# A change to a kernel

A Trainium2 kernel in raw Bass. Each change is traced through the code before it is run; then its result is given, and at the end why.

## The inputs

From the reference program:

~~~python
D_MODEL = 1024
BATCH = 1
SEQ = 256
DEPTH = 2
MEM_LEN = 256
EPS = 1e-6
CONV_A_WIDTH = D_MODEL // 2
CONV_A_KERNEL = 31
DIL_PATTERNS = ((128, 1), (512, 4), (2048, 16))
DIL_GROUPS = len(DIL_PATTERNS)
DIL_HEADS = 4
DIL_HEAD_DIM = 64
DIL_WIDTH = DIL_GROUPS * DIL_HEADS * DIL_HEAD_DIM
DIL_OUT = DIL_HEADS * DIL_HEAD_DIM
BLOCK = 128
SC_WIDTH = D_MODEL // 2
SC_KERNEL = 3
N_BRANCH = 3
OFF_A = 0
OFF_Q = OFF_A + 2 * CONV_A_WIDTH
OFF_K = OFF_Q + DIL_WIDTH
OFF_V = OFF_K + DIL_WIDTH
OFF_CB = OFF_V + DIL_WIDTH
OFF_CC = OFF_CB + SC_WIDTH
OFF_CH = OFF_CC + SC_WIDTH
OFF_G = OFF_CH + SC_WIDTH
N_IN = OFF_G + N_BRANCH * D_MODEL
XATTN_HEADS = 4
XATTN_HEAD_DIM = D_MODEL // XATTN_HEADS
D_FF = ((8 * D_MODEL // 3 + 255) // 256) * 256
N_EXPERTS = 8
TOP_K = 2
MOE_FF = 7 * D_MODEL // 2
N_DENSE = (DEPTH + 1) // 2
N_MOE = DEPTH // 2
kernel_name = "hybrid_conv_dilated_shortconv_moe_block"
_drawn_inputs = setup_inputs
def setup_inputs(seed: int = 0) -> dict:
    key = jax.random.key(seed)
    ks = iter(jax.random.split(key, 40))
    def nrm(shape, scale):
        return jax.random.normal(next(ks), shape, jnp.float32) * scale
    def gain(shape):
        return 1.0 + nrm(shape, 0.02)
    L = DEPTH
    return {
        "x": nrm((BATCH, SEQ, D_MODEL), 1.0),
        "mem": nrm((BATCH, MEM_LEN, D_MODEL), 1.0),
        "norm_mix_g": gain((L, D_MODEL)),
        "w_in": nrm((L, D_MODEL, N_IN), D_MODEL ** -0.5),
        "b_in": nrm((L, N_IN), 0.02),
        "a_conv_w": nrm((L, CONV_A_KERNEL, CONV_A_WIDTH), CONV_A_KERNEL ** -0.5),
        "a_conv_b": nrm((L, CONV_A_WIDTH), 0.02),
        "a_ln_g": gain((L, CONV_A_WIDTH)),
        "a_ln_b": nrm((L, CONV_A_WIDTH), 0.02),
        "a_w_out": nrm((L, CONV_A_WIDTH, D_MODEL), CONV_A_WIDTH ** -0.5),
        "b_w_out": nrm((L, DIL_OUT, D_MODEL), DIL_OUT ** -0.5),
        "c_conv_w": nrm((L, SC_KERNEL, SC_WIDTH), SC_KERNEL ** -0.5),
        "c_w_out": nrm((L, SC_WIDTH, D_MODEL), SC_WIDTH ** -0.5),
        "w_o": nrm((L, D_MODEL, D_MODEL), D_MODEL ** -0.5),
        "norm_x_g": gain((L, D_MODEL)),
        "norm_mem_g": gain((L, D_MODEL)),
        "xq_w": nrm((L, D_MODEL, D_MODEL), D_MODEL ** -0.5),
        "xk_w": nrm((L, D_MODEL, D_MODEL), D_MODEL ** -0.5),
        "xv_w": nrm((L, D_MODEL, D_MODEL), D_MODEL ** -0.5),
        "xo_w": nrm((L, D_MODEL, D_MODEL), D_MODEL ** -0.5),
        "norm_ffn_g": gain((L, D_MODEL)),
        "ffn_w1": nrm((N_DENSE, D_MODEL, D_FF), D_MODEL ** -0.5),
        "ffn_w3": nrm((N_DENSE, D_MODEL, D_FF), D_MODEL ** -0.5),
        "ffn_w2": nrm((N_DENSE, D_FF, D_MODEL), D_FF ** -0.5),
        "moe_router": nrm((N_MOE, D_MODEL, N_EXPERTS), D_MODEL ** -0.5),
        "moe_w1": nrm((N_MOE, N_EXPERTS, D_MODEL, MOE_FF), D_MODEL ** -0.5),
        "moe_w3": nrm((N_MOE, N_EXPERTS, D_MODEL, MOE_FF), D_MODEL ** -0.5),
        "moe_w2": nrm((N_MOE, N_EXPERTS, MOE_FF, D_MODEL), MOE_FF ** -0.5),
        "final_g": gain((D_MODEL,)),
    }
def setup_inputs(seed=0):
    import zlib
    import numpy as np
    out = dict(_drawn_inputs(seed))
    spreads = {}
    factors = {'a_ln_b': 2.807,
     'norm_x_g': 5.042,
     'norm_mem_g': 4.225,
     'final_g': 7.495,
     'norm_ffn_g': 3.41}
    for name, (base, spread) in spreads.items():
        noise = np.random.default_rng([zlib.crc32(name.encode()), seed]).standard_normal(out[name].shape)
        drawn = base * np.exp(spread * noise) if base else spread * noise
        out[name] = __import__('jax').numpy.asarray(drawn.astype(out[name].dtype))
    for name, factor in factors.items():
        out[name] = (out[name] * factor).astype(out[name].dtype)
    return out
~~~

## The kernel

This version passes the check below. Parts that the changes do not touch are left out, as marked.

~~~python
import concourse.bass as bass
from concourse import mybir
from contextlib import ExitStack
F32 = mybir.dt.float32
F32R = mybir.dt.float32r
BF16 = mybir.dt.bfloat16
U32 = mybir.dt.uint32
I32 = mybir.dt.int32
ALU = mybir.AluOpType
ACT = mybir.ActivationFunctionType
AX = mybir.AxisListType
P = 128
D = 1024
S = 256
DB = D // P
TB = S // P
# ... lines 17 to 21 left out
GROUPS, HEADS, DH = 3, 4, 64
# ... lines 23 to 25 left out
NE, EFF = 8, 3584
FSTEPS = EFF // 512
SLOTS = 128
RAW, SPLIT = 6, 3
# ... lines 30 to 38 left out
AT = {what: c for c, what in enumerate(PLAN)}
IN_BLOCK = {"aval": 0, "agate": 2, "q": 4, "k": 7, "v": 10, "cb": 13, "cc": 15, "ch": 17, "ga": 19, "gb": 23, "gc": 27}
C_FFN = len(PLAN)
HEAD_AT = [10, 13, 16, 19]
OT_AT = 23
CONV_C_AT = {17: (0, 1), 20: (2, 3)}
C_AT = 21
LN_AT = (29, 31)
# ... lines 47 to 53 stand in the diff
EXTRA = MOE + NE * PER_E - EXTRAS
SUMMED = (1, 2, 4, 5)
G_MIX, G_X, G_MEM, G_FFN, A_CB, A_LG, A_LB, C_CW = 0, 16, 32, 48, 64, 72, 80, 88
def trunk(nc, x, mem, norm_mix_g, b_in, a_conv_w, a_conv_b, a_ln_g, a_ln_b, c_conv_w, norm_x_g, norm_mem_g,
          norm_ffn_g, moe_router, final_g, stream, out):
    with ExitStack() as ctx:
        def sb(name, shape, dt=F32):
            return ctx.enter_context(nc.sbuf_tensor(name, shape, dt))
        def sem(name):
            return ctx.enter_context(nc.semaphore(name))
        raw = sb("raw", [P, RAW, CW])
# ... lines 65 to 68 left out
        xT = sb("xT", [P, DB, S])
# ... lines 70 to 72 left out
        ident = sb("ident", [P, P])
# ... lines 74 to 78 left out
        bank = [ctx.enter_context(nc.psum_tensor(f"bank{i}", [P, 512], F32)) for i in range(8)]
        def u(at, *shape):
            size = 1
            for s_ in shape:
                size *= s_
            ap = U[:, at:at + size]
            if len(shape) == 2:
                return ap.rearrange("p (a b) -> p a b", a=shape[0])
            if len(shape) == 3:
                return ap.rearrange("p (a b c) -> p a b c", a=shape[0], b=shape[1])
            return ap
# ... lines 90 to 114 left out
        vx = u(8192, TB, D)
        probx = u(10240, XH * TB, S)
        pTx = u(12288, XH * TB, S)
        m_hi, m_lo = v(0, DB, S), v(2048, DB, S)
# ... lines 119 to 121 left out
        zeros = zerosf.bitcast(BF16)
        htok = u(4096, TB, D)
        sel = u(6144, TB, NE, SLOTS)
        wsel = u(8448, TB, NE, SLOTS)
# ... lines 126 to 138 stand in the diff
        iota8 = rt[:, 616:624]
        cntu = sb("cntu", [P, 1], U32)
        eT_hi, eT_lo = v(0, 512), v(512, 512)
        he_hi, he_lo = v(2048, D), v(3072, D)
        xin = u(4096, TB, D)
        min_ = memhat[:].rearrange("p a b -> p (a b)").rearrange("p (t d) -> p t d", t=TB)
        msq = u(9856, DB, S)
        prow = u(8192, 4, P)
        dist = U[:, 8704:8960].bitcast(I32)
        rest = U[:, 8960:9216].bitcast(I32)
        ban = u(9216, 2, S)
# ... lines 150 to 155 stand in the diff
        hi_ready = sem("hi_ready")
        lo_ready = sem("lo_ready")
        w_used = sem("w_used")
        in_par, in_x, in_mem, in_vb, in_rt = (sem(s_) for s_ in ("in_par", "in_x", "in_mem", "in_vb", "in_rt"))
        const = sem("const")
        rt_const = sem("rt_const")
# ... lines 162 to 182 left out
        ln_xc, ln_sq, ln_rt, ln_y = (sem(s_) for s_ in ("ln_xc", "ln_sq", "ln_rt", "ln_y"))
        a_f, a_hi_s, a_lo_s = sem("a_f"), sem("a_hi_s"), sem("a_lo_s")
        sc_done, mx_ready, pr_ready, pt_done, pT_ready, pv_done, o_ready = (
            sem(s_) for s_ in ("sc_done", "mx_ready", "pr_ready", "pt_done", "pT_ready", "pv_done", "o_ready"))
        oT_done, o_hi_s, o_lo_s = sem("oT_done"), sem("o_hi_s"), sem("o_lo_s")
        mg_hi_s, mg_lo_s = sem("mg_hi_s"), sem("mg_lo_s")
        xs_done, xm_ready, xp_ready, xn_ready, xpt_done, xpT_ready, xpv_done, xo_hi_s, xo_lo_s = (
            sem(s_) for s_ in ("xs_done", "xm_ready", "xp_ready", "xn_ready", "xpt_done", "xpT_ready",
# ... lines 191 to 194 left out
        rl_done, ht_done, ht_ready, rl_ready, re_ready, route = (
            sem(s_) for s_ in ("rl_done", "ht_done", "ht_ready", "rl_ready", "re_ready", "route"))
        mk_ready, cnt_done, count_ready, sel0_ready, sel_ready, wt_done, wt_ready = (
            sem(s_) for s_ in ("mk_ready", "cnt_done", "count_ready", "sel0_ready", "sel_ready", "wt_done", "wt_ready"))
        ga_done, he_hi_s, he_lo_s, e_silu, e_g, e_tr, e_hi, e_lo, y_ev, y_sc, y_add = (
# ... lines 200 to 205 stand in the diff
            sem(s_) for s_ in ("fo_done", "fo_sq", "fo_ms", "fo_rt", "fo_ready", "out_sent"))
        dve_own = sem("dve_own")
        round_own = sem("round_own")
        block = ctx.enter_context(nc.Block())
# ... lines 210 to 216 left out
        def landed(n):
            if EXTRA <= n < EXTRA + EXTRAS:
                return extra[n - EXTRA], w_extra[n - EXTRA], 16
            at, times = slot(n, int(n > EXTRA))
# ... lines 221 to 225 left out
        def taken(n):
# ... lines 227 to 230 left out
            mine = by_vector(n)
# ... lines 232 to 237 left out
        def _(sp):
            def load(at, src, wait=None, words=CW):
                if wait is not None:
                    sp.wait_ge(lo_ready, wait)
                sp.dma_start(raw[:, at, 0:words], src[:, 0:words]).then_inc(w_raw[at], 16)
# ... lines 243 to 247 left out
            for lay in range(LAYERS):
                b = BASE[lay]
                for c, (what, i) in enumerate(PLAN):
                    n = b + c
                    if c == RAW:
# ... lines 253 to 257 left out
                        sp.dma_start(vbias, b_in[lay:lay + 1, 2560:3328].to_broadcast([P, 768])).then_inc(in_vb, 16)
# ... lines 259 to 268 left out
            def experts(r):
                first = MOE + NE * PER_E * r
                def fetch(e, c):
# ... lines 272 to 277 left out
                    else:
                        at, _ = slot(first + c, r)
# ... lines 280 to 314 left out
            sp.dma_start(gfin, final_g.rearrange("(a d) -> a d", a=1).to_broadcast([P, D])).then_inc(in_fin, 16)
# ... lines 316 to 322 left out
        def _(gp):
            gp.memset(small[:, 32:33], EPS).then_inc(const, 1)
            gp.memset(ident[:], 0.0).then_inc(const, 1)
            gp.memset(ones[:], 1.0 / D).then_inc(const, 1)
            gp.iota(dist, pattern=[[-1, S]], base=P, channel_multiplier=1).then_inc(const, 1)
            gp.wait_ge(const, 4)
            gp.affine_select(out=ident[:], in_=ident[:], compare_op=ALU.not_equal, fill=1.0, base=0,
                             pattern=[[-1, P]], channel_multiplier=1).then_inc(const, 1)
            for lay in range(LAYERS):
                b = BASE[lay]
                if lay:
                    gp.wait_ge(h_lo_s, 16)
                else:
                    gp.wait_ge(tr_done, 5)
                gp.memset(apad[:, :, 0:KA - 1], 0.0).then_inc(pads, 1)
                gp.memset(cpad[:, :, 0:KC - 1], 0.0).then_inc(pads, 1)
                if lay == 0:
                    for k in range(4):
                        gp.wait_ge(msq_ready, k + 1)
                        gp.tensor_tensor(msq[:, 2 * k, :], msq[:, 2 * k, :], msq[:, 2 * k + 1, :], ALU.add).then_inc(msq_sum, 1)
                for branch, (out_, gate) in enumerate((("cout", "gc"), ("bout", "gb"), ("aout", "ga"))):
                    for i in range(4):
                        later = max(AT[out_, i // 2], AT[gate, i])
                        s_, val = taken(b + later)
                        gp.wait_ge(s_, val)
                        yb, mb, gb = Y[:, 2 * i:2 * i + 2, :], merged[:, 2 * i:2 * i + 2, :], sg[:, i % 2, :, :]
                        if branch == 0:
                            gp.tensor_tensor(mb, mb, yb, ALU.mult).then_inc(gated, 1)
                        else:
                            gp.tensor_tensor(yb, gb, yb, ALU.mult).then_inc(product, 1)
                            gp.wait_ge(product, 8 * lay + 4 * (branch - 1) + i + 1)
                            gp.tensor_tensor(mb, mb, yb, ALU.add).then_inc(gated, 1)
                for q in (3 * lay + 1, 3 * lay + 2):
                    sums = 5 * SUMMED.index(q)
                    for pair in range(3):
                        gp.wait_ge(sq_ready, 4 * q + pair + 1)
                        gp.tensor_tensor(sq[:, 2 * pair, :], sq[:, 2 * pair, :], sq[:, 2 * pair + 1, :], ALU.add)\
                          .then_inc(sq_sum, 1)
                        if pair:
                            gp.wait_ge(sq_sum, sums + 2 * pair)
                            gp.tensor_tensor(sq[:, 0, :], sq[:, 0, :], sq[:, 2 * pair, :], ALU.add).then_inc(sq_sum, 1)
            gp.wait_ge(hf_ready, 24)
            gp.iota(iota, pattern=[[1, P]], base=0, channel_multiplier=0,
                    allow_small_or_imprecise_dtypes=True).then_inc(rt_const, 1)
            gp.iota(iota8, pattern=[[1, NE]], base=0, channel_multiplier=0,
                    allow_small_or_imprecise_dtypes=True).then_inc(rt_const, 1)
            gp.memset(allone, 1.0).then_inc(rt_const, 1)
# ... lines 370 to 377 stand in the diff
                act.wait_ge(arrived, value)
                if used is not None:
                    act.wait_ge(w_used, used)
                act.activation(whi[:, n % SPLIT, 0:words], src[:, 0:words], ACT.Copy).then_inc(hi_ready, 1)
            def split(n):
                split_at(*landed(n), n, n - SPLIT + 1 if n >= SPLIT else None, used_words(n))
# ... lines 384 to 394 left out
            def norm_hi(q):
                for pair in range(4):
                    act.wait_ge(hf_ready, 4 * q + pair + 1)
                    act.activation(h_hl[:, 0, 2 * pair:2 * pair + 2, :], hf[:, 2 * pair:2 * pair + 2, :],
                                   ACT.Copy).then_inc(h_hi_s, 1)
# ... lines 400 to 403 left out
            for at, src in ((G_MIX, norm_mix_g), (G_X, norm_x_g), (G_MEM, norm_mem_g), (G_FFN, norm_ffn_g),
                            (A_CB, a_conv_b), (A_LG, a_ln_g), (A_LB, a_ln_b)):
                m = src.shape[0] * src.shape[1] // P
                act.dma_start(prow[at:at + m, 3, :], src.rearrange("l (c p) -> (l c) p", p=P)).then_inc(in_par, 16)
# ... lines 408 to 415 left out
            act.activation(par[:, 3, 0:112], bank[0][:, 384:496], ACT.Copy).then_inc(par_ready, 1)
# ... lines 417 to 437 left out
            def head_pT(lay, h):
# ... lines 439 to 441 left out
                act.activation(pT1[:, 2, :], bank[6][:, 0:256], ACT.Copy).then_inc(pT_ready, 1)
            def post(n):
# ... lines 444 to 471 left out
                elif what in ("xk", "xq", "xv"):
# ... lines 473 to 475 left out
                    act.activation(dst, src, ACT.Copy).then_inc(out_act, 1)
# ... lines 477 to 480 left out
                if n == 0:
                    act.wait_ge(tr_done, 9)
                    for k in range(4):
                        act.activation(memhat[:, 2 * k:2 * k + 2, :], bank[4 + k][:].rearrange("p (a b) -> p a b", a=2),
                                       ACT.Copy).then_inc(mT_ready, 1)
# ... lines 486 to 492 left out
                if c == C_AT:
                    act.wait_ge(c_f, lay + 1)
                    act.activation(c_hi, cacc, ACT.Copy).then_inc(c_hi_s, 1)
# ... lines 496 to 498 left out
                if c == LN_AT[1]:
# ... lines 500 to 503 left out
                    for k in range(AB):
                        ins = act.activation(asq[:, k, :], aacc[:, k, :], ACT.Silu,
                                             scale=par[:, 3, A_LG + 4 * lay + k:A_LG + 4 * lay + k + 1],
# ... lines 507 to 509 left out
                    act.activation(a_hi, asq, ACT.Copy).then_inc(a_hi_s, 1)
# ... lines 511 to 516 left out
                if c == OT_AT:
                    act.wait_ge(oT_done, lay + 1)
                    act.activation(o_hi, bank[4][:].rearrange("p (a b) -> p a b", a=2), ACT.Copy).then_inc(o_hi_s, 1)
                if c == MEM_AT[1]:
                    for half in range(2):
                        act.wait_ge(mf_ready, 2 * lay + half + 1)
                        act.activation(m_hi[:, 4 * half:4 * half + 4, :], hf[:, 4 * half:4 * half + 4, :],
                                       ACT.Copy).then_inc(m_hi_s, 1)
                if c == AT["ga", 3]:
                    for pair in range(4):
                        act.wait_ge(gated, 12 * lay + 8 + pair + 1)
                        act.activation(h_hl[:, 0, 2 * pair:2 * pair + 2, :], merged[:, 2 * pair:2 * pair + 2, :],
                                       ACT.Copy).then_inc(mg_hi_s, 1)
# ... lines 530 to 540 left out
                if c == AT["xv", 2]:
                    for i in range(4):
                        act.wait_ge(xpt_done, 4 * lay + i + 1)
                        act.activation(pTx[:, 2 * i:2 * i + 2, :], bank[4 + i][:].rearrange("p (a b) -> p a b", a=2),
                                       ACT.Copy).then_inc(xpT_ready, 1)
                if c == AT["xv", 3]:
                    for i in range(4):
                        act.wait_ge(xpv_done, 4 * lay + i + 1)
                        act.activation(h_hl[:, 0, 2 * i:2 * i + 2, :], bank[4 + i][:].rearrange("p (a b) -> p a b", a=2),
                                       ACT.Copy).then_inc(xo_hi_s, 1)
# ... lines 551 to 555 left out
            def ffn_act(i, j, f0):
# ... lines 557 to 559 left out
                act.activation(g_hi[:, j, :], gf[:, j, :], ACT.Copy).then_inc(g_hi_s, 1)
            for lay in range(LAYERS):
# ... lines 562 to 590 left out
                else:
                    for n in range(MOE - SPLIT, MOE):
                        post(n)
                        split(n + SPLIT)
            act.activation(small[:, 34:35], small[:, 32:33], ACT.Exp)
            for i in range(4):
                act.wait_ge(ht_done, i + 1)
                act.activation(htok[:, i // 2, 512 * (i % 2):512 * (i % 2) + 512], bank[i][:], ACT.Copy)\
                   .then_inc(ht_ready, 1)
# ... lines 600 to 605 stand in the diff
                def gathered(count):
                    act.wait_ge(ga_done, count)
                    for k in range(2):
                        ins = act.activation(he_hi[:, 512 * k:512 * k + 512], bank[2 + k][:], ACT.Copy)
                    ins.then_inc(he_hi_s, 1)
                def transposed(count):
                    act.wait_ge(e_tr, count)
                    act.activation(eT_hi, bank[6][:], ACT.Copy).then_inc(e_hi, 1)
# ... lines 614 to 626 stand in the diff
                    for c in range(SPLIT, PER_E + SPLIT):
                        for f in range(FSTEPS):
                            w1b = 1 if f == 0 else 6 * f - 1
                            if c == w1b + SPLIT:
# ... lines 631 to 634 left out
                            if f and c == w1b + SPLIT:
                                transposed(k_e + f)
                        if c == PER_E:
                            transposed(k_e + FSTEPS)
                            if last:
                                before_root()
                            else:
# ... lines 642 to 650 stand in the diff
                            if last:
                                split(n_e + c)
                            else:
                                at, times = slot(n0, r)
                                split_at(raw[:, at, :], w_raw[at], PER_E // RAW * 16 * e + 16 * times, n0, n_e + c - SPLIT + 1)
# ... lines 656 to 675 left out
        def _(dve):
            own = [0]
            def mine(ins):
                own[0] += 1
                ins.then_inc(dve_own, 1)
            def settled():
                dve.wait_ge(dve_own, own[0])
            def split_at(src, n, value, words=CW):
                dve.wait_ge(hi_ready, value)
                dve.tensor_tensor(wlo[:, n % SPLIT, 0:words], src[:, 0:words],
                                  whi[:, n % SPLIT, 0:words].bitcast(F32), ALU.subtract).then_inc(lo_ready, 1)
# ... lines 687 to 743 left out
            def conv_c_ops(lay, blocks):
                for k in range(KC):
                    for c in blocks:
                        at = C_CW + 12 * lay + 4 * k + c
# ... lines 748 to 756 left out
            def head_mask(lay, h):
# ... lines 758 to 769 left out
                dve.tensor_scalar(small[:, 0:2], small[:, 2:4], -1.0, None, ALU.mult).then_inc(mx_ready, 1)
# ... lines 771 to 778 left out
            def post(n):
# ... lines 780 to 784 left out
                if what in ("aval", "ch"):
                    s_, val = taken(n - 1)
                    dve.wait_ge(s_, val)
                    dve.wait_ge(pads, 2 * (lay + 1))
                    for k in range(2):
                        at = 2 * i + k
# ... lines 791 to 808 left out
                if c in (AT["aval", 1], AT["ch", 0] + 1, AT["ch", 1] + 1):
                    s_, val = taken(b + AT["aval", 1] if c < 10 else b + AT["ch", 0] if c < 18 else b + AT["ch", 1])
# ... lines 811 to 819 left out
                if c == C_AT:
                    dve.wait_ge(conv_c, taps[1])
                    s_, val = taken(b + AT["cb", 1])
# ... lines 823 to 829 left out
                if c == LN_AT[0]:
                    dve.wait_ge(ln_st, 2 * lay + 1)
                    dve.scalar_tensor_tensor(aacc, bank[ln_bank(b + LN_AT[0] + 1)][:, 0:256].unsqueeze(1).to_broadcast([P, AB, S]),
                                             -float(D) / AW, aacc, op0=ALU.mult, op1=ALU.add).then_inc(ln_xc, 1)
                if c == LN_AT[1]:
# ... lines 835 to 837 left out
                    dve.tensor_tensor(aacc, aacc, rstd[:].unsqueeze(1).to_broadcast([P, AB, S]), ALU.mult).then_inc(ln_y, 1)
# ... lines 839 to 844 left out
                if c == MEM_AT[0]:
                    settled()
                    for half in range(2):
                        for k in range(4 * half, 4 * half + 4):
                            at = G_MEM + 8 * lay + k
# ... lines 850 to 865 left out
                if c == AT["xv", 0]:
                    for i in range(4):
# ... lines 868 to 871 left out
                        dve.tensor_scalar(small[:, 8 + 2 * i:10 + 2 * i], small[:, 24 + 2 * i:26 + 2 * i], -1.0 / 16, None,
                                          ALU.mult).then_inc(xm_ready, 2)
# ... lines 874 to 890 left out
            def ffn_dve(i, j):
                dve.wait_ge(silu_s, i + 1)
                dve.tensor_tensor(gf[:, j, :], bank[2 * j + 1][:], sil[:, j, :], ALU.mult).then_inc(g_s, 1)
# ... lines 894 to 941 left out
            dve.tensor_copy(idxf, idxu[:]).then_inc(rl_ready, 1)
            dve.wait_ge(rl_ready, 1)
            dve.wait_ge(rt_const, 4)
# ... lines 945 to 948 left out
            dve.tensor_tensor(msk, oh0, oh1, ALU.add).then_inc(mk_ready, 1)
# ... lines 950 to 956 left out
            def weights():
                dve.wait_ge(re_ready, 1)
                mine(dve.tensor_scalar(wts[:, 4:6], wts[:, 2:4], 1.0, None, ALU.add))
                settled()
                mine(dve.reciprocal(wts[:, 6:8], wts[:, 4:6]))
                settled()
                mine(dve.tensor_tensor(wts[:, 8:10], wts[:, 2:4], wts[:, 6:8], ALU.mult))
                for b in range(TB):
                    mine(dve.tensor_scalar(comb[:, b, :], oh0[:, b, :], wts[:, 6 + b:7 + b], None, ALU.mult))
                settled()
                for b in range(TB):
# ... lines 968 to 975 stand in the diff
                    ins = dve.tensor_scalar(sel[:, b, 0, :], iota, posr[:, b, 0:1], None, ALU.is_equal)
                ins.then_inc(sel0_ready, 1)
                if r == 0:
                    weights()
                for b in range(TB):
                    ins = dve.tensor_tensor(sel[:, b, 1:NE, :], iota.unsqueeze(1).to_broadcast([P, NE - 1, SLOTS]),
                                            posr[:, b, 1:NE].unsqueeze(2).to_broadcast([P, NE - 1, SLOTS]), ALU.is_equal)
# ... lines 983 to 992 stand in the diff
                        ins = dve.tensor_tensor(he_lo[:, 512 * k:512 * k + 512], bank[2 + k][:],
                                                he_hi[:, 512 * k:512 * k + 512].bitcast(F32), ALU.subtract)
                    ins.then_inc(he_lo_s, 1)
# ... lines 996 to 998 left out
                def scattered(count, q):
                    dve.wait_ge(y_sc, count)
                    xb = xT[:, 2 * q:2 * q + 2, :]
                    dve.tensor_tensor(xb, bank[7][:].rearrange("p (a b) -> p a b", a=2), xb, ALU.add).then_inc(y_add, 1)
                if r:
# ... lines 1004 to 1009 stand in the diff
                        for f in range(FSTEPS):
                            w1b = 1 if f == 0 else 6 * f - 1
                            w3b = w1b + 2
                            if f and c == w1b + SPLIT:
                                transposed(k_e + f)
                            if c == w3b + SPLIT:
# ... lines 1016 to 1031 stand in the diff
                                split(first + PER_E * e + c)
                            else:
                                split_at(raw[:, slot(n0, r)[0], :], n0, PER_E * e + n0 + 1)
                with dve.Fori(0, NE - 1) as e:
                    body(e, False)
                body(NE - 1, True)
            settled()
            experts(0)
            most = dve.value_load(cntu[0:1, 0:1])
            with dve.If(most > SLOTS):
# ... lines 1042 to 1045 left out
            for t in range(TB):
# ... lines 1047 to 1052 left out
                for i in range(2):
                    dve.scalar_tensor_tensor(yout[:, t, 512 * i:512 * i + 512], bank[FINAL_BANK[2 * t + i]][:],
                                             small[:, 6 + t:7 + t], gfin[:, 512 * i:512 * i + 512],
                                             op0=ALU.mult, op1=ALU.mult).then_inc(fo_ready, 1)
        @block.tensor
        def _(pe):
# ... lines 1059 to 1067 left out
            def free(n):
                lay, c = local(n)
                if c >= 2:
                    s_, val = taken(n - 2)
                    pe.wait_ge(s_, val)
# ... lines 1073 to 1138 left out
            def scores(lay, h):
                if h == 0:
                    s_, val = taken(BASE[lay] + AT["k", 2])
                    pe.wait_ge(s_, val)
# ... lines 1143 to 1158 left out
            def weigh(lay, h):
                k = 4 * lay + h
                pe.wait_ge(pT_ready, k + 1)
                if h == 0:
                    s_, val = taken(BASE[lay] + AT["v", 2])
                    pe.wait_ge(s_, val)
                for g in range(GROUPS):
                    at = 256 * g + DH * h
                    pe.matmul(bank[7][:, 0:64], pT0[:, g, :], vtok[:, 0, at:at + DH], start=g == 0, stop=g == GROUPS - 1)
                for g in range(GROUPS):
                    at = 256 * g + DH * h
# ... lines 1170 to 1173 left out
            for lay in range(LAYERS):
                b = BASE[lay]
                for c, (what, i) in enumerate(PLAN):
# ... lines 1177 to 1180 left out
                    if n == 3:
                        pe.wait_ge(msq_sum, 4)
                        stat(msq[:, 0:DB:2, :], DB // 2).then_inc(mss_done, 1)
# ... lines 1184 to 1209 left out
                    if c == AT["xv", 1]:
                        for cc in (AT["xk", 3], AT["xq", 3]):
                            s_, val = taken(b + cc)
                            pe.wait_ge(s_, val)
# ... lines 1214 to 1228 left out
                    if c == AT["xo", 0]:
                        s_, val = taken(b + AT["xv", 3])
                        pe.wait_ge(s_, val)
                        for hh in range(XH):
                            pe.wait_ge(xpT_ready, 4 * lay + hh + 1)
                            for o in range(2):
                                for m in range(TB):
                                    at = 256 * hh + P * o
# ... lines 1237 to 1268 left out
                if lay == 0:
# ... lines 1270 to 1279 left out
                    def down(n0, value, steps, j):
                        pe.wait_ge(lo_ready, value)
                        pe.wait_ge(g_lo_s, steps)
                        for o in range(DB):
                            for k in range(2):
                                hid = tuple(a[:, j, 256 * k:256 * k + 256] for a in (g_hi, g_lo))
                                ins = three(bank[4 + o // 2][:, 256 * (o % 2):256 * (o % 2) + 256],
                                            wt(n0, k, D, P * o, P), hid, False, False,
                                            skip_group_check=True)
# ... lines 1289 to 1302 left out
                    for pair in range(4):
                        norm_pair(3, pair)
            def rows(i):
                for k in range(4):
# ... lines 1307 to 1312 stand in the diff
                    pe.wait_ge(hf_ready, 20 + k // 2 + 1)
                ins = pe.matmul(bank[7][0:NE, 256:512], router[:, k, :], hf[:, k, :], start=k == 0, stop=k == DB - 1)
            ins.then_inc(rl_done, 1)
            pe.wait_ge(lt_ready, 1)
            for t in range(TB):
                ins = pe.transpose(bank[7][:, 256 + NE * t:256 + NE * t + NE], lgT[:, P * t:P * t + P], ident[0:NE, 0:NE])
# ... lines 1319 to 1324 stand in the diff
            pe.matmul(bank[7][:, 296:304], allone, msk[:, 0, :], start=True, stop=False)
            pe.matmul(bank[7][:, 296:304], strict, msk[:, 1, :], start=False, stop=True)
            pe.matmul(bank[7][:, 304:312], allone, msk[:, 0, :], start=True, stop=False)
# ... lines 1328 to 1335 stand in the diff
                def gather(e):
                    for c in range(DB):
                        for t in range(TB):
                            ins = pe.matmul(bank[2 + c // 4][:, P * (c % 4):P * (c % 4) + P], htok[:, t, P * c:P * c + P],
                                            sel[:, t, bass.ds(e, 1), :].rearrange("p a b -> p (a b)"),
                                            start=t == 0, stop=t == TB - 1)
                    ins.then_inc(ga_done, 1)
# ... lines 1343 to 1355 left out
                def down(c, e, f, half, k_e):
# ... lines 1357 to 1360 left out
                    for k in range(2):
                        at = P * (2 * half + k)
                        hid = (eT_hi[:, at:at + P], eT_lo[:, at:at + P])
                        for o in range(2):
                            ins = three(bank[4 + o][:], hid, wt(n0, k, D, 512 * o, 512), f == 0 and half == 0 and k == 0,
                                        f == FSTEPS - 1 and half == 1 and k == 1)
                    ins.then_inc(w_used, 1)
                def scatter(e, q):
                    for o in range(2):
                        c = 2 * q + o
# ... lines 1371 to 1386 stand in the diff
                                  ident[:], start=k == 0, stop=False, skip_group_check=True)
                def body(e, last):
                    k_e = FSTEPS * e + NE * FSTEPS * r
                    pe.wait_ge(he_lo_s, e + 8 * r + 1)
                    c = 0
                    for f in range(FSTEPS + 1):
# ... lines 1393 to 1396 left out
                            up(c, e, bank[bk][:])
                            up(c + 1, e, bank[bk][:])
                            c += 2
# ... lines 1400 to 1406 stand in the diff
                                final_rows(i)
# ... lines 1408 to 1424 stand in the diff
                            down(c + 1, e, f - 1, 1, k_e)
                            c += 2
                with pe.Fori(0, NE - 1) as e:
                    body(e, False)
                body(NE - 1, True)
                pe.wait_ge(y_ev, NE * (r + 1) + 1)
                pe.wait_ge(y_half, r + 1)
            experts(0)
            pe.wait_ge(count_ready, 1)
            most = pe.value_load(cntu[0:1, 0:1])
            with pe.If(most > SLOTS):
                experts(1)
            with pe.Else():
                pe.nop()
            for i in range(4):
                t, half = divmod(i, 2)
                pe.matmul(bank[FINAL_BANK[i]][:], wselT[:, NE, P * t:P * t + P], y[:, 512 * half:512 * half + 512],
                          start=False, stop=True, skip_group_check=True).then_inc(fo_done, 1)
_OUT = ((1, 256, 1024), "float32")
def packed(inputs):
# ... lines 1445 to 1449 left out
    for lay in range(LAYERS):
# ... lines 1451 to 1453 left out
        for c, (what, i) in enumerate(PLAN):
            n = BASE[lay] + c
            if what in IN_BLOCK:
                at = 256 * (IN_BLOCK[what] + i)
# ... lines 1458 to 1473 left out
    for e in range(NE):
        w1, w3, w2 = (inputs[name][0, e] for name in ("moe_w1", "moe_w3", "moe_w2"))
        for f in range(FSTEPS + 1):
# ... lines 1477 to 1481 left out
            if f:
                for half in range(2):
                    at = 512 * (f - 1) + 256 * half
# ... lines 1485 to 1504 left out
~~~

## The check

Each version is built for the chip and then run in the instruction-level simulator with its race detector on. The run must end, and the outputs must be finite and agree with the reference within bounds. A version can fail by a data race, a semaphore race, a deadlock, NaN or inf, wrong values, a read of memory that it has not written, or a refusal by the build. The simulator fills memory that was never written with NaN and refuses most reads of bytes that still belong to an earlier tile.

## Change 1, to the kernel above

~~~diff
--- before.py
+++ after.py
@@ -47,7 +47,7 @@
 MEM_AT = (34, 35)
 CONV_A_AT = dict(zip(range(3, 29), (5, 7, 7, 7, 7, 7, 7, 0, 5, 5, 0, 7, 7, 0, 1, 5, 0, 1, 2, 6, 6, 7, 7, 7, 7, 4)))
 BASE = [0, 57 + 3 * FFB]
-WT_BANK, FINAL_BANK = (0, 1, 4, 5), (2, 3, 7, 0)
+WT_BANK, XT_BANK, FINAL_BANK = (0, 1, 4, 5), (4, 5, 6, 1), (2, 3, 7, 0)
 MOE = BASE[1] + 57
 PER_E = 6 * FSTEPS
 EXTRAS = 3
@@ -126,13 +126,20 @@
         esil, eg = u(8448, 2, 512), u(9472, 512)
         wselT = u(10496, NE + 1, S)
         lgT = U[0:NE, 10752:11008]
+        xtok, hg, xa = u(10496, TB, D), u(10496, D), u(10496, TB, D)
         y = u(12800, D)
         rt = U[:, 13824:14720]
         iota = rt[:, 0:128]
         strict = rt[:, 128:256]
         allone = rt[:, 256:384]
-        lg, top, idxf, oh0, oh1, msk, comb, posm, posr = (
-            rt[:, 448 + 16 * i:464 + 16 * i].rearrange("p (b e) -> p b e", e=NE) for i in range(9))
+        lg, top, idxf, oh0, oh1, msk, posm, posr = (
+            rt[:, 448 + 16 * i:464 + 16 * i].rearrange("p (b e) -> p b e", e=NE) for i in range(8))
+        facts = rt[:, 624:644].rearrange("p (b f) -> p b f", f=2 + NE)
+        comb = facts[:, :, 2:2 + NE]
+        spare, minus_spare = rt[:, 645:646], rt[:, 646:647]
+        wslot, wcur = rt[:, 648:656], rt[:, 656:657]
+        place = rt[:, 664:672]
+        gidx, sidx = sb("gidx", [P, NE], U32), sb("sidx", [P, NE], U32)
         idxu = sb("idxu", [P, TB, NE], U32)
         wts = rt[:, 592:608]
         cntf = rt[:, 608:609]
@@ -150,6 +157,8 @@
         yout = u(4096, TB, D)
         gfin = u(6144, D)
         fsq = u(2048, 4, 512)
+        hrow = nc.dram_tensor("hrow", [S, D], F32).ap()
+        xacc = nc.dram_tensor("xacc", [S + SLOTS, D], F32).ap()
         extra = [memhat[:].rearrange("p a b -> p (a b)"), U[:, 0:2048], U[:, 2048:4096]]
         w_raw = [sem(f"w_raw{i}") for i in range(RAW)]
         w_extra = [sem(f"w_extra{i}") for i in range(EXTRAS)]
@@ -200,6 +209,10 @@
             sem(s_) for s_ in ("ga_done", "he_hi_s", "he_lo_s", "e_silu", "e_g", "e_tr", "e_hi",
                                "e_lo", "y_ev", "y_sc", "y_add"))
         y_half = sem("y_half")
+        xt_done, xt_ready, scr_in, ix_done, ix_ready, st_done, st_ready, hg_in, wc_ready, y_sent, xa_in = (
+            sem(s_) for s_ in ("xt_done", "xt_ready", "scr_in", "ix_done", "ix_ready", "st_done", "st_ready", "hg_in",
+                               "wc_ready", "y_sent", "xa_in"))
+        xa_done, x_back = sem("xa_done"), sem("x_back")
         wt_kept = sem("wt_kept")
         in_fin = sem("in_fin")
         fo_done, fo_sq, fo_ms, fo_rt, fo_ready, out_sent = (
@@ -370,8 +383,36 @@
             gp.wait_ge(rt_const, 3)
             gp.affine_select(out=strict, in_=allone, compare_op=ALU.is_gt, fill=0.0, base=0,
                              pattern=[[1, P]], channel_multiplier=-1).then_inc(rt_const, 1)
-            gp.memset(wselT[:, 0, :], 0.0).then_inc(rt_const, 1)
+            for t in range(TB):
+                gp.iota(facts[:, t, 0:1], pattern=[[0, 1]], base=P * t, channel_multiplier=1,
+                        allow_small_or_imprecise_dtypes=True).then_inc(rt_const, 1)
+            gp.iota(spare, pattern=[[0, 1]], base=S, channel_multiplier=1,
+                    allow_small_or_imprecise_dtypes=True).then_inc(rt_const, 1)
+            gp.iota(minus_spare, pattern=[[0, 1]], base=-S, channel_multiplier=-1,
+                    allow_small_or_imprecise_dtypes=True).then_inc(rt_const, 1)
+            gp.memset(facts[:, :, 1:2], 1.0).then_inc(rt_const, 1)
             gp.memset(y, 0.0).then_inc(y_ev, 1)
+            gp.wait_ge(ht_ready, 4)
+            gp.dma_start(hrow.rearrange("(b p) d -> p b d", p=P), htok).then_inc(scr_in, 16)
+            gp.wait_ge(xt_ready, 4)
+            gp.dma_start(xacc[0:S, :].rearrange("(b p) d -> p b d", p=P), xtok).then_inc(scr_in, 16)
+            gp.dma_start(xacc[S:S + SLOTS, :], xtok[:, 0, :]).then_inc(scr_in, 16)
+            gp.wait_ge(scr_in, 48)
+            gp.wait_ge(ix_ready, 1)
+            for e in range(NE):
+                if e:
+                    gp.wait_ge(y_sent, 16 * e)
+                gp.tensor_copy(wcur, wslot[:, e:e + 1]).then_inc(wc_ready, 1)
+                if e < NE - 1:
+                    gp.wait_ge(ga_done, e + 1)
+                    gp.indirect_dma_start(out=hg, out_offset=None, in_=hrow,
+                                          in_offset=bass.IndirectOffsetOnAxis(ap=gidx[:, e + 1:e + 2], axis=0))\
+                      .then_inc(hg_in, 16)
+                    gp.wait_ge(y_ev, e + 2)
+                    gp.indirect_dma_start(out=xacc, out_offset=bass.IndirectOffsetOnAxis(ap=sidx[:, e:e + 1], axis=0),
+                                          in_=y, in_offset=None, compute_op=ALU.add).then_inc(y_sent, 16)
+            gp.wait_ge(ga_done, NE)
+            gp.dma_start(xa, xacc[0:S, :].rearrange("(b p) d -> p b d", p=P)).then_inc(xa_in, 16)
         @block.scalar
         def _(act):
             def split_at(src, arrived, value, n, used, words=CW):
@@ -600,6 +641,10 @@
                 if i == 1:
                     act.wait_ge(rl_ready, 1)
                     act.activation(wts[:, 2:4], wts[:, 0:2], ACT.Exp).then_inc(re_ready, 1)
+            for i in range(4):
+                act.wait_ge(xt_done, i + 1)
+                act.activation(xtok[:, i // 2, 512 * (i % 2):512 * (i % 2) + 512], bank[XT_BANK[i]][:], ACT.Copy)\
+                   .then_inc(xt_ready, 1)
             act.activation(small[:, 35:36], small[:, 32:33], ACT.Silu)
             def experts(r):
                 first = MOE + NE * PER_E * r
@@ -614,13 +659,19 @@
                 if r:
                     for c in range(SPLIT):
                         split(first + c)
+                    act.wait_ge(x_back, 4)
                     act.activation(wselT[:, 0, :], wselT[:, NE, :], ACT.Copy).then_inc(wt_kept, 1)
                     act.wait_ge(wt_kept, 1)
                 gathered(8 * r + 1)
-                for i in range(4):
-                    act.wait_ge(wt_done, 4 * r + i + 1)
-                    act.activation(wselT[:, 1 + 2 * i:3 + 2 * i, :], bank[WT_BANK[i]][:].rearrange("p (a b) -> p a b", a=2),
-                                   ACT.Copy).then_inc(wt_ready, 1)
+                if r == 0:
+                    act.wait_ge(st_done, 1)
+                    act.activation(wselT[:, NE, :], bank[6][:, 0:256], ACT.Copy).then_inc(st_ready, 1)
+                else:
+                    for i in range(4):
+                        act.wait_ge(wt_done, i + 1)
+                        act.activation(wselT[:, 1 + 2 * i:3 + 2 * i, :],
+                                       bank[WT_BANK[i]][:].rearrange("p (a b) -> p a b", a=2),
+                                       ACT.Copy).then_inc(wt_ready, 1)
                 def body(e, last):
                     n_e = PER_E * e + first
                     k_e = FSTEPS * e + NE * FSTEPS * r
@@ -642,9 +693,16 @@
                                 gathered(e + 8 * r + 2)
                         if c == PER_E + 2:
                             act.wait_ge(w_used, n_e + PER_E)
-                            act.wait_ge(y_add, 4 * e + 32 * r + 4)
+                            if r:
+                                act.wait_ge(y_add, 4 * e + 4)
+                            else:
+                                act.wait_ge(wc_ready, e + 1)
                             for k in range(1 if last else 2):
-                                ins = act.activation(y[:, 512 * k:512 * k + 512], bank[4 + k][:], ACT.Copy)
+                                yk = y[:, 512 * k:512 * k + 512]
+                                if r:
+                                    ins = act.activation(yk, bank[4 + k][:], ACT.Copy)
+                                else:
+                                    ins = act.activation(yk, bank[4 + k][:], ACT.Copy, scale=wcur)
                             ins.then_inc(y_ev, 1)
                         if not (last and c >= PER_E):
                             n0 = first + c
@@ -968,8 +1026,23 @@
                     mine(dve.scalar_tensor_tensor(comb[:, b, :], oh1[:, b, :], wts[:, 8 + b:9 + b], comb[:, b, :],
                                                   op0=ALU.mult, op1=ALU.add))
                 settled()
+            def places():
+                dve.wait_ge(ix_done, 1)
+                found = bank[7][:, 0:80].rearrange("p (e f) -> p e f", f=2 + NE)
+                dve.tensor_copy(gidx[:], found[:, :, 0])
+                mine(dve.tensor_copy(place, found[:, :, 0]))
+                settled()
+                mine(dve.scalar_tensor_tensor(place, found[:, :, 1], minus_spare, place, op0=ALU.mult, op1=ALU.add))
+                dve.tensor_copy(wslot, bank[7][:, 2:80:3 + NE])
+                settled()
+                dve.tensor_scalar(sidx[:], place, spare, None, ALU.add).then_inc(ix_ready, 1)
             def experts(r):
                 first = MOE + NE * PER_E * r
+                if r:
+                    for q in range(4):
+                        dve.wait_ge(xa_done, q + 1)
+                        dve.tensor_copy(xT[:, 2 * q:2 * q + 2, :], bank[7][:].rearrange("p (a b) -> p a b", a=2))\
+                           .then_inc(x_back, 1)
                 dve.tensor_scalar(posr, posm, -1.0 - SLOTS * r, None, ALU.add).then_inc(round_own, 1)
                 dve.wait_ge(round_own, 2 * r + 1)
                 for b in range(TB):
@@ -983,10 +1056,11 @@
                 ins.then_inc(round_own, 1)
                 dve.wait_ge(sel0_ready, r + 1)
                 dve.wait_ge(round_own, 2 * r + 2)
-                for b in range(TB):
-                    ins = dve.tensor_tensor(wsel[:, b, :, :], sel[:, b, 0:NE, :],
-                                            comb[:, b, :].unsqueeze(2).to_broadcast([P, NE, SLOTS]), ALU.mult)
-                ins.then_inc(sel_ready, 1)
+                if r:
+                    for b in range(TB):
+                        ins = dve.tensor_tensor(wsel[:, b, :, :], sel[:, b, 0:NE, :],
+                                                comb[:, b, :].unsqueeze(2).to_broadcast([P, NE, SLOTS]), ALU.mult)
+                    ins.then_inc(sel_ready, 1)
                 def gathered(count):
                     dve.wait_ge(he_hi_s, count)
                     for k in range(2):
@@ -1004,6 +1078,8 @@
                     for c in range(SPLIT):
                         split(first + c)
                 gathered(8 * r + 1)
+                if r == 0:
+                    places()
                 def body(e, last):
                     k_e = FSTEPS * e + NE * FSTEPS * r
                     for c in range(SPLIT, PER_E + SPLIT):
@@ -1016,16 +1092,21 @@
                                 dve.wait_ge(e_silu, k_e + f + 1)
                                 dve.wait_ge(w_used, PER_E * e + first + w3b + 1)
                                 dve.tensor_tensor(eg, bank[2 * (f % 2) + 1][:], esil[:, f % 2, :], ALU.mult).then_inc(e_g, 1)
-                            if f < 4 and c == w3b + SPLIT + 1:
-                                scattered(4 * e + 32 * r + f + 1, f)
+                            if r and f < 4 and c == w3b + SPLIT + 1:
+                                scattered(4 * e + f + 1, f)
                         if c == PER_E:
                             transposed(k_e + FSTEPS)
                             if not last:
                                 gathered(e + 8 * r + 2)
                         if last and c == PER_E + 2:
                             dve.wait_ge(w_used, PER_E * e + first + PER_E)
-                            dve.wait_ge(y_add, 32 * (r + 1))
-                            dve.tensor_copy(y[:, 512:D], bank[5][:]).then_inc(y_half, 1)
+                            if r:
+                                dve.wait_ge(y_add, 32)
+                                ins = dve.tensor_copy(y[:, 512:D], bank[5][:])
+                            else:
+                                dve.wait_ge(wc_ready, NE)
+                                ins = dve.tensor_scalar(y[:, 512:D], bank[5][:], wcur, None, ALU.mult)
+                            ins.then_inc(y_half, 1)
                         if not (last and c >= PER_E):
                             n0 = first + c
                             if last:
@@ -1307,6 +1388,11 @@
                     c = 4 * (i % 2) + k
                     ins = pe.transpose(bank[i][:, P * k:P * k + P], hf[:, c, P * (i // 2):P * (i // 2) + P], ident[:])
                 ins.then_inc(ht_done, 1)
+            def xrows(i):
+                for k in range(4):
+                    c = 4 * (i % 2) + k
+                    ins = pe.transpose(bank[XT_BANK[i]][:, P * k:P * k + P], xT[:, c, P * (i // 2):P * (i // 2) + P], ident[:])
+                ins.then_inc(xt_done, 1)
             pe.wait_ge(in_rt, 16)
             for k in range(DB):
                 if k % 2 == 0:
@@ -1319,6 +1405,8 @@
             ins.then_inc(lt_done, 1)
             for i in range(2):
                 rows(i)
+            for i in range(3):
+                xrows(i)
             pe.wait_ge(mk_ready, 1)
             pe.wait_ge(rt_const, 4)
             pe.matmul(bank[7][:, 288:296], strict, msk[:, 0, :], start=True, stop=True)
@@ -1328,8 +1416,18 @@
             pe.matmul(bank[7][:, 304:312], allone, msk[:, 1, :], start=False, stop=True).then_inc(cnt_done, 1)
             for i in range(2, 4):
                 rows(i)
+            pe.wait_ge(ht_ready, 2)
+            xrows(3)
             def experts(r):
                 first = MOE + NE * PER_E * r
+                if r:
+                    for q in range(4):
+                        if q:
+                            pe.wait_ge(x_back, q)
+                        for k in range(4):
+                            c, t = 2 * q + k // 2, k % 2
+                            ins = pe.transpose(bank[7][:, P * k:P * k + P], xa[:, t, P * c:P * c + P], ident[:])
+                        ins.then_inc(xa_done, 1)
                 pe.wait_ge(sel0_ready, r + 1)
                 if r == 0:
                     pe.wait_ge(ht_ready, 4)
@@ -1371,16 +1469,39 @@
                         ins = pe.matmul(bank[7][:, 256 * o:256 * o + 256], y[:, P * c:P * c + P],
                                         wselT[:, bass.ds(e, 1), :].rearrange("p a b -> p (a b)"), start=True, stop=True)
                     ins.then_inc(y_sc, 1)
+                def brought(e):
+                    pe.wait_ge(hg_in, 16 * e + 16)
+                    for c in range(DB):
+                        ins = pe.transpose(bank[2 + c // 4][:, P * (c % 4):P * (c % 4) + P], hg[:, P * c:P * c + P], ident[:])
+                    ins.then_inc(ga_done, 1)
                 gather(0)
-                pe.wait_ge(rt_const, 5)
-                pe.wait_ge(sel_ready, r + 1)
-                for i in range(4):
-                    for k in range(4):
-                        e, t = 2 * i + k // 2, k % 2
-                        ins = pe.transpose(bank[WT_BANK[i]][:, P * k:P * k + P], wsel[:, t, e, :], ident[:])
-                    ins.then_inc(wt_done, 1)
-                pe.wait_ge(wt_ready, 4 * r + 2)
+                if r == 0:
+                    pe.wait_ge(rt_const, 9)
+                    pe.wait_ge(round_own, 2)
+                    pe.wait_ge(xt_ready, 4)
+                    for t in range(TB):
+                        ins = pe.transpose(bank[6][:, P * t:P * t + P], sel[:, t, NE - 1, :], ident[:])
+                    ins.then_inc(st_done, 1)
+                    for e in range(NE):
+                        for t in range(TB):
+                            ins = pe.matmul(bank[7][:, (2 + NE) * e:(2 + NE) * e + 2 + NE], sel[:, t, e, :], facts[:, t, :],
+                                            start=t == 0, stop=t == TB - 1)
+                    ins.then_inc(ix_done, 1)
+                    pe.wait_ge(st_ready, 1)
+                else:
+                    pe.wait_ge(sel_ready, 1)
+                    for i in range(4):
+                        for k in range(4):
+                            e, t = 2 * i + k // 2, k % 2
+                            ins = pe.transpose(bank[WT_BANK[i]][:, P * k:P * k + P], wsel[:, t, e, :], ident[:])
+                        ins.then_inc(wt_done, 1)
+                    pe.wait_ge(wt_ready, 2)
                 def final_rows(i):
+                    if r == 0:
+                        at = 512 * (i % 2)
+                        pe.matmul(bank[FINAL_BANK[i]][:], ident[:], xa[:, i // 2, at:at + 512],
+                                  start=True, stop=False, skip_group_check=True)
+                        return
                     for k in range(4):
                         c = 4 * (i % 2) + k
                         pe.matmul(bank[FINAL_BANK[i]][:, P * k:P * k + P], xT[:, c, P * (i // 2):P * (i // 2) + P],
@@ -1400,7 +1521,10 @@
                         if f:
                             turn(f - 1, k_e)
                         if last and f == FSTEPS - 2:
-                            pe.wait_ge(y_add, 32 * (r + 1))
+                            if r:
+                                pe.wait_ge(y_add, 32)
+                            else:
+                                pe.wait_ge(xa_in, 16)
                             final_rows(2)
                         if last and f == FSTEPS - 1:
                             for i in range(2):
@@ -1408,17 +1532,19 @@
                         if f == FSTEPS:
                             if last:
                                 final_rows(3)
+                            elif r:
+                                gather(e + 1)
                             else:
-                                gather(e + 1)
+                                brought(e)
                         if f < FSTEPS:
                             up(c, e, bank[bk + 1][:])
                             up(c + 1, e, bank[bk + 1][:])
                             c += 2
-                        if f < 4:
-                            if f == 0:
-                                pe.wait_ge(y_ev, e + 8 * r + 1)
-                            else:
-                                pe.wait_ge(y_add, 4 * e + 32 * r + f)
+                        if f == 0:
+                            pe.wait_ge(y_ev, e + 8 * r + 1)
+                        if r and f < 4:
+                            if f:
+                                pe.wait_ge(y_add, 4 * e + f)
                             scatter(e, f)
                         if f:
                             down(c, e, f - 1, 0, k_e)
~~~

### Trace

1. The hunks, in order.
 - `XT_BANK = (4, 5, 6, 1)`.
 - `xtok`, `hg`, `xa` alias `wselT` at U 10496. `comb` moves into `facts` (rt 624:644). New `spare`, `minus_spare`, `wslot`, `wcur`, `place`, `gidx`, `sidx`.
 - DRAM tensors `hrow` [256,1024] and `xacc` [384,1024].
 - Thirteen new semaphores.
 - Pool: iotas (`rt_const` to 9), stores to DRAM, then a loop of index gather and accumulate scatter.
 - Scalar: evacuates `xtok`, keeps `wselT[:, NE]`, scales y by `wcur`.
 - Vector: `places()`; in round 1, restores `xT` and counts `y_add` from 0.
 - Tensor: `xrows`, `brought`, the index matmuls, new `final_rows`; scatter only when `r`.

2. Layout in U. `xtok` and `xa` span 10496..12544 and `hg` spans 10496..11520. `wselT[:, NE, :]` starts at 10496+8*256 = 12544 and ends at 12800, where y starts. The kept row is therefore untouched by all three. In rt, eight 16-word pieces end at 576, then come wts 592:608, cntf 608, iota8 616:624, facts 624:644, 645, 646, 648:656, 656 and 664:672. rt is 896 wide, so nothing overlaps.

3. Does `xtok` overwrite `lgT` (10752:11008, partitions 0..7)? Scalar writes `xtok` only after `ht_done` 4 and `xt_done` 1. Tensor reads `lgT` in the transposes before `rows(0)`, and the Trainium skill's PSUM page says matmuls complete in program order. `ht_done` 4 also lies behind `pe.wait_ge(mk_ready, 1)`, so Vector's earlier layer work is ordered too. Closed.

4. Banks of `xrows`. Banks 4, 5 and 6 are written after `hf_ready` 24. Bank 1 held `rows(1)`, and `pe.wait_ge(ht_ready, 2)` covers its evacuation. Later writers are bank 6 (`st` transposes), banks 4 and 5 (`down`) and bank 1 (`up`), all behind `pe.wait_ge(xt_ready, 4)`. `gather(0)` uses banks 2 and 3 behind `ht_ready` 4. The last users of 4..6 in the attention part are left out, but `hf` follows from their results.

5. `rt_const`. Three, then strict makes 4, two facts iotas 6, spare 7, minus_spare 8, memset 9. Tensor waits for 9 before the index matmuls. Column 0 is 128t+p and column 1 is 1.0. `comb` is written in `weights()`, which runs before the instruction that raises `round_own` to 2, and Tensor waits for 2. All of `facts` is written and ordered.

6. Index arithmetic. The output is [slot, 10] per expert at columns 10e. An occupied slot with token t gives (t, 1, comb row). Its `place` is t-(256+p), and adding `spare` 256+p gives t. An empty slot gives 0+0+256+p, at most 383 in 384 rows. Spare rows are distinct by p and an expert's tokens are distinct, so no destination index repeats within one scatter DMA, as the Trainium skill's DMA page requires. `wslot` takes columns 10e+2+e = 2, 13, ..., 79; `2:80:11` gives exactly those eight. Values up to 383 are exact in fp32.

7. `places()` ordering. `place` is written, settled, used with `minus_spare`, settled, then read for `sidx`. `gidx` and `wslot` carry no increment, but `ix_ready` sits on a later Vector instruction, and that queue is strict FIFO. Only Pool reads them, after `ix_ready` 1. Bank 7's older counts feed `posm`, before `round_own` 2. Its next writer in round 0 is `final_rows(2)`, behind `xa_in`, which follows `ix_ready`. Closed.

8. Pool loop, e=0. `scr_in` 48 is the total of three stores, so `hrow`, `xacc` and its spare rows have landed and `xtok` has been read. `wcur` is copied, `wc_ready` 1. `ga_done` 1 comes from `gather(0)`; rows for expert 1 go into `hg`, `hg_in` 16. `y_ev` >= 2 means memset plus expert 0's evacuation; then the scatter, `y_sent` 16.

9. e=3: wait `y_sent` 48. `y_ev` 4 was already met at the end of trip 2, so Scalar has finished reading the old `wcur`. `ga_done` 4 means `brought(2)` has read `hg`. Expert 4 lands at `hg_in` 64, and `brought(3)` waits 16*3+16 = 64. Scalar writes y for expert 3 only after `wc_ready` 4, which follows `y_sent` 48. Accumulates into `xacc` are one at a time, as the DMA page's warning demands.

10. e=7: wait `y_sent` 112, copy `wcur`, `wc_ready` 8, no DMA in the loop. Then `ga_done` 8 (1+7) frees `hg` and the `xa` load reads `xacc` after all seven accumulates. Scalar and Vector both write their half of y for expert 7 after `wc_ready` 8.

11. Is there a cycle? Scalar in body(e) waits for `gathered(e+2)`, hence for `brought(e)`, hence for `hg_in` 16e+16. Pool issues that gather after `y_sent` 16e, which needs `y_ev` e+1, raised in Scalar's body(e-1). For the last expert, `xa_in` needs `y_ev` 8, from body(6). At the start Scalar's four `xtok` copies need `xt_done` 4, which needs `ht_ready` 2, issued earlier by Scalar. `st_ready` follows `gathered(1)`, which only needs `gather(0)`. No cycle.

12. With y_add gone from round 0, is y's first Scalar write ordered after Pool's memset? Tensor waits `y_ev` >= 1 at f=0, and Scalar waits on the later `w_used`. Closed.

13. `brought` against `gather`. The transpose of `hg[:, 128c:128c+128]` gives [d, slot] in bank 2+c//4, the same layout. Empty slots now carry token 0's row, but `wslot` is 0, so y is zero there and lands in a spare row. Everything stays finite.

14. Final sum. `ident.T @ xa[:, t, 512-half]` gives token rows with seven experts added. Then `wselT[:, NE, 128t..].T @ y` adds expert 7, with plain selection and y already weighted by `wcur`. The weight enters once. Banks 2, 3, 7, 0 get start=True over all 512 columns and a closing start=False.

15. Round 1, if taken. `xa` is transposed through bank 7, each q behind `x_back` q, and `wselT[:, 0]` is overwritten only after `x_back` 4. It takes row NE with the leftover weighted y of expert 7, which is consistent. `y_add` runs 4e+f, total 32, matching `y_add` 32. `y_ev` enters at 9 = 8+1. The `wt` waits start at 1, and 2 covers banks 0 and 1.

16. Legality. Indirect and accumulating DMAs issue from Pool in fp32, as the DMA page's engine table asks. Pool touches only SBUF here. `scale=wcur` is a [128,1] operand, which the ScalarE page allows. Growth is 64 bytes per partition. The total of semaphores cannot be formed from the printed lines. The wait before the `gfin` load (over `sel`) is left out, but `sel` is read no later than before.

17. Weighing. No fault found. The riskiest access is the gather into `hg`, which aliases `xtok` and the previous rows; `gp.wait_ge(scr_in, 48)` and `gp.wait_ge(ga_done, e + 1)` close it. The reuse of y under the scatter is closed by `wc_ready`, raised after `y_sent`. What remains is the unseen semaphore total and builder details of the indirect DMAs. The forecast is a pass.

Verdict before the run: it passes the check (chance of passing: 82 in 100).

### Result

The version passed the check. It also gave the right result on a Trainium2 chip.

## Why change 1 passed

A near version failed with a data race:

~~~text
PsumBankConflict: PSUM bank conflict (core 0): DVE READ(bank7) and the earlier PE WRITE(bank7) both use PSUM bank 7, partitions 0-31, and nothing orders them: the earlier instruction is PE instruction #7425 and engine DVE is only synchronized with PE instructions through #7423.
Prior Instruction I-12480 :  PE Matmult out=[dt.float32@bank7_set+384:[[512, 128], [1, 128]]] in=[dt.float32@ident_set:[[128, 128], [1, 128]], dt.float32@U_set+8064:[[14720, 128], [1, 128]]] start_tensor_calc=True stop_tensor_calc=True is_transpose=True tile_size=(128, 128) tile_position=(0, 0)  update:S[st_done]++1
[cut]
~~~

From that version to this one:

~~~diff
--- before.py
+++ after.py
@@ -666,5 +666,5 @@
                 if r == 0:
                     act.wait_ge(st_done, 1)
-                    act.activation(wselT[:, NE, :], bank[7][:, 256:512], ACT.Copy).then_inc(st_ready, 1)
+                    act.activation(wselT[:, NE, :], bank[6][:, 0:256], ACT.Copy).then_inc(st_ready, 1)
                 else:
                     for i in range(4):
@@ -1479,4 +1479,8 @@
                     pe.wait_ge(rt_const, 9)
                     pe.wait_ge(round_own, 2)
+                    pe.wait_ge(xt_ready, 4)
+                    for t in range(TB):
+                        ins = pe.transpose(bank[6][:, P * t:P * t + P], sel[:, t, NE - 1, :], ident[:])
+                    ins.then_inc(st_done, 1)
                     for e in range(NE):
                         for t in range(TB):
@@ -1484,8 +1488,5 @@
                                             start=t == 0, stop=t == TB - 1)
                     ins.then_inc(ix_done, 1)
-                    for t in range(TB):
-                        ins = pe.transpose(bank[7][:, 256 + P * t:256 + P * t + P], sel[:, t, NE - 1, :], ident[:])
-                    ins.then_inc(st_done, 1)
-                    pe.wait_ge(xt_ready, 4)
+                    pe.wait_ge(st_ready, 1)
                 else:
                     pe.wait_ge(sel_ready, 1)
@@ -1555,6 +1556,4 @@
                 pe.wait_ge(y_ev, NE * (r + 1) + 1)
                 pe.wait_ge(y_half, r + 1)
-                if r == 0:
-                    pe.wait_ge(st_ready, 1)
             experts(0)
             pe.wait_ge(count_ready, 1)
~~~

The tight place is bank 7 after `ix_done`. `places()` reads `bank[7][:, 0:80]`, so Tensor must not write that bank until Vector is finished. The passing version puts the `st` transposes in `bank[6][:, 0:256]`, ahead of the index matmuls. The next printed round-0 writer of bank 7 is `final_rows(2)`, behind `pe.wait_ge(xa_in, 16)`. Pool issues that load only after `gp.wait_ge(ix_ready, 1)`, and `ix_ready` sits on the last instruction of `places()`.

The near version issued both transposes into columns 256:512 of bank 7 after the matmul carrying `ix_done`. The message names the second: `bank7_set+384`, source U+8064 = 6144+1024+896, update `st_done`. Vector was synchronized only through #7423, likely the last index matmul, while the transpose is #7425. The Vector reader is cut off; likely a read in `places()`. Disjoint columns do not help: the message and the Trainium skill's PSUM page both judge by bank and 32-partition quadrant, and that page gives this pair as `PSUM_COLLISION`.

Bank 6 has its own guards in this version: `pe.wait_ge(xt_ready, 4)` before the transposes, since `XT_BANK[2]` is 6, and `pe.wait_ge(st_ready, 1)` before the experts' use of bank 6, which Scalar reads in `transposed`.

The trace in hindsight. The forecast was right. Step 7 decided it: it names the next bank 7 writer and the chain `xa_in`, `ix_ready`. Step 4 closes the earlier tenant of bank 6. One gap: step 11 uses `st_ready` only in the search for a cycle, so no step closes Scalar's read of bank 6 against the later expert transposes; `pe.wait_ge(st_ready, 1)` does. Step 4 rested on left-out lines for the last attention users of banks 4 to 6, and step 16 for the semaphore total and the `gfin` wait. The build settles the semaphore total, and the result settles the builder details of the indirect DMAs for this input. Whether round 1 was taken is not printed, so step 15 may be not run.

To carry over. When a change puts a small result in a PSUM bank for Vector to read, list every Tensor write to that bank, in any column, issued after the signalling matmul, and find for each the wait that follows Vector's last read. If such a write moves to another bank, check that bank's previous reader and next writer too.
